# A change to a kernel

A Trainium2 kernel in raw Bass. Each change is traced through the code before it is run; then its result is given, and at the end why.

## The inputs

From the reference program:

~~~python
D_MODEL = 2048
BATCH = 1
SEQ = 256
DEPTH = 2
CHUNK = 64
Q_BLOCK = 128
HEAD_DIM = 128
EPS = 1e-6
NEG = -1e30
A_HEADS = D_MODEL // (2 * HEAD_DIM)
A_LEFT_CHUNKS = 8
A_BAND = (A_LEFT_CHUNKS + 1) * CHUNK
A_REL_CLIP = 128
B_HEADS = D_MODEL // (4 * HEAD_DIM)
B_V_DIM = 2 * HEAD_DIM
C_HEADS = D_MODEL // HEAD_DIM
C_LATENT = D_MODEL // 8
IDX_HEADS = 8
IDX_DIM = 64
IDX_TOPK = 256
T5_BUCKETS = 32
T5_MAX_DIST = 128
T5_HEADS = B_HEADS + C_HEADS
D_FF = ((8 * D_MODEL + 3 * 256 - 1) // (3 * 256)) * 256
A_W = A_HEADS * HEAD_DIM
B_QK_W = B_HEADS * 2 * HEAD_DIM
B_V_W = B_HEADS * B_V_DIM
EVEN_PROJ = 3 * A_W + 2 * B_QK_W + B_V_W
EVEN_MIX = A_W + B_V_W
C_Q_W = C_HEADS * HEAD_DIM
ODD_PROJ = C_Q_W + C_LATENT + IDX_HEADS * IDX_DIM + IDX_DIM + IDX_HEADS
N_EVEN = (DEPTH + 1) // 2
N_ODD = DEPTH // 2
DEPTH_2 = 1
D_MIX = D_MODEL
C_CONV = D_MIX // 2
HEAD_DIM_2 = 64
N_HEADS = (D_MIX - C_CONV) // HEAD_DIM_2
N_KV = 2
GROUP = N_HEADS // N_KV
CONV_WIDTH = 31
def setup_inputs(seed=0):
    out = dict(first_inputs(seed))
    for name, value in second_inputs(seed + 1).items():
        if name != "x":
            out[name + "_2"] = value
    return out
def setup_inputs(seed=0):
    import zlib
    import numpy as np
    out = dict(_drawn_inputs(seed))
    spreads = {}
    factors = {'ffn_norm': 3.153,
     'final_norm': 5.817,
     'b_subln': 3.859,
     'c_kv_norm': 8.0,
     'b_in_2': 8.0,
     'conv_b_2': 25.689,
     'conv_ln_g_2': 3.733,
     'conv_ln_b_2': 29.855,
     'sinks_2': 26.337,
     'b_out_2': 27.392,
     'ln_b_2': 2.885}
    for name, (base, spread) in spreads.items():
        noise = np.random.default_rng([zlib.crc32(name.encode()), seed]).standard_normal(out[name].shape)
        drawn = base * np.exp(spread * noise) if base else spread * noise
        out[name] = __import__('jax').numpy.asarray(drawn.astype(out[name].dtype))
    for name, factor in factors.items():
        out[name] = (out[name] * factor).astype(out[name].dtype)
    return out
~~~

## The kernel

This version passes the check below. Parts that the changes do not touch are left out, as marked.

~~~python
import numpy as np
import concourse.bass as bass
from concourse import mybir
F32, F32R = mybir.dt.float32, mybir.dt.float32r
ACT, ALU = mybir.ActivationFunctionType, mybir.AluOpType
P = 128
D, S, FF = 2048, 256, 5632
KT, FT = D // P, FF // P
NEG = -1e30
LOWEST = -3e38
EPS, LN_EPS = 1e-6, 1e-5
HD = 128
# ... lines 13 to 25 left out
class Seg:
# ... lines 27 to 34 left out
    def first(self, k):
# ... lines 36 to 38 left out
    def group(self, i, k):
        return self.gb + k + self.G * i
    def end(self, i, k):
        return self.ub + self.first(k + 1) + self.U * i
def build(nc, a):
# ... lines 44 to 54 left out
    hs = sb("hs", [P, KT, 2, S], F32R)
# ... lines 56 to 103 left out
    turnb = at("turnb", [P, 4, S], F32, off[0] - 6144)
# ... lines 105 to 124 left out
    PS = nc.alloc_psum_tensor("PS", [P, 2, 512], F32)
# ... lines 126 to 128 left out
    per_use = {"n": {"sq": 8, "D": 6, "A": 2, "hi": 16, "lo": 16, "T": 4},
# ... lines 130 to 155 left out
    s_hi, s_lo = sem("hi"), sem("lo")
    s_mm = sem("mm")
    s_cross, s_drain = sem("cross"), sem("drain")
    def hi(e, u, j):
# ... lines 160 to 163 left out
    def lo(e, u, j):
# ... lines 165 to 167 left out
    def load(e, seg, i, j, src, wide=0):
# ... lines 169 to 178 left out
    def mul_T(e, bank, j, k0, rhs, first, last, tiles=(0, 1)):
        w = ws[j % RING]
        for kk in range(UK):
            for c in tiles:
                wh, wl = (w[:, kk, h, c * P:(c + 1) * P] for h in (0, 1))
                both = rhs[:, k0 + kk].rearrange("p h s -> p (h s)")
                st, end = first and kk == 0, last and kk == UK - 1
# ... lines 186 to 191 left out
    def mul_N(e, bank, j, k0, lhs, first, last):
        w = ws[j % RING]
        for kk in range(UK):
            for b in (0, 1):
                xh, xl = (lhs[:, k0 + kk, h, b * P:(b + 1) * P] for h in (0, 1))
                for n, (x_, h) in enumerate(((xh, 0), (xh, 1), (xl, 0))):
                    ins = e.matmul(PG[:, bank + b, 0:UC], x_, w[:, kk, h, :], start=first and kk == 0 and n == 0,
                                   stop=last and kk == UK - 1 and n == 2)
        return ins
    def mul_W(e, j, k0, lhs, first, last, out, ready=lambda kk: None):
        w = ws[j % RING].rearrange("p (k m) h c -> p k m h c", m=2)
        for kk in (0, 1):
            ready(kk)
            for b in (0, 1):
                xh, xl = (lhs[:, k0 + kk, h, b * P:(b + 1) * P] for h in (0, 1))
                for n, (x_, h) in enumerate(((xh, 0), (xh, 1), (xl, 0))):
                    ins = e.matmul(out[:, b, :], x_, w[:, kk, :, h, :], start=first and kk == 0 and n == 0, stop=last and kk == 1 and n == 2)
        return ins
    def group_pe(e, seg, i, k, mul, hooks={}, h_wait=None, free=None, in_halves=False):
        n = seg.groups[k]
        if free:
            free()
        else:
            e.wait_ge(s_drain, seg.group(i, k) + 1)
        for j in range(n):
            jj = seg.first(k) + j
            if not (in_halves and j == 0):
                e.wait_ge(s_lo, seg.unit(i, jj) + RING + 1)
            if h_wait:
                h_wait(j)
            mul(e, seg.banks[k], jj, j, j == 0, j == n - 1).then_inc(s_mm, 1)
            if j in hooks:
                hooks[j]()
    def group_side(e, seg, i, k, split, drain, hooks={}, more=True):
        n = seg.groups[k]
        for j in range(n):
            jj = seg.first(k) + j
            if ("early", j) in hooks:
                hooks["early", j]()
            late = ("late", j) in hooks
            if j == n - 1 and not late:
                drain(i)
            if more:
                split(e, seg.unit(i, jj) + AHEAD, jj)
            if late:
                hooks["late", j]()
                drain(i)
            if j in hooks:
                hooks[j]()
    def T_mul(rhs):
        return lambda e, bank, jj, j, first, last: mul_T(e, bank, jj, UK * j, rhs, first, last)
    def N_mul(lhs):
        return lambda e, bank, jj, j, first, last: mul_N(e, bank, jj, UK * j, lhs, first, last)
    def W_mul(lhs):
        return lambda e, bank, jj, j, first, last: mul_W(e, jj, 2 * j, lhs, first, last, PG[:, bank:bank + 2])
# ... lines 247 to 256 left out
    gD1 = Seg(1, [22] * 4, [0, 2, 0, 2])
# ... lines 258 to 265 left out
    in_two = [sg.ub + 8 * g + j for sg, p in ((gA, "A"), (gBs, "B")) for g, kind in enumerate(order_of[p]) if kind == "X" for j in range(8)]
# ... lines 267 to 290 left out
    def stream(seg, source, unroll=False, begun=0, wide=0):
        def sp(e):
            def body(i, first=False, last=False):
                for k, n in enumerate(seg.groups):
                    for j in range(n):
                        if not (first and seg.first(k) + j < begun):
                            load(e, seg, i, seg.first(k) + j, source(i, k, j), wide)
# ... lines 298 to 305 left out
    def crossing(e, seg, i, k, m=2):
# ... lines 307 to 309 left out
    def scaled_drain(e, seg, i, k, dst, crossed, n, scale=1.0):
# ... lines 311 to 317 left out
    def x_load(e, c, part=slice(0, QT), name=""):
        at_ = slice(c * QT + part.start, c * QT + part.stop)
# ... lines 320 to 358 left out
    def setup_dve(e):
        rise(e, "dve")
        e.sem_inc(s_drain, 2)
# ... lines 362 to 371 left out
        lo(e, 1, 1)
        slice_lo(e, 0, (2, 3))
        lo(e, 2, 2)
        slice_lo(e, 1)
        lo(e, 3, 3)
        lines_first(e)
    def slice_lo(e, c, tiles=range(4)):
        hs_lo(e, "n0", 0, c, lambda t: stage(2 * c + t // 2)[:, t % 2, :], tiles)
    def slice_hi(e, c, tiles=range(4)):
        hs_hi(e, "n0", 0, c, lambda t: stage(2 * c + t // 2)[:, t % 2, :], tiles)
    def lines_first(e):
# ... lines 383 to 388 left out
        for b, n0 in enumerate(T5_STARTS):
            n1 = T5_STARTS[b + 1] if b < 15 else 256
            e.tensor_copy(lineB[:, P + n0:P + n1], tab[:, b:b + 1].to_broadcast([20, n1 - n0])).then_inc(sem("lines"), 1)
    def lines_second(e):
        w(e, "tabD", 3)
        for b, n0 in enumerate(T5_STARTS):
# ... lines 395 to 422 left out
    def setup_act(e):
        rise(e, "act")
        def table(part, n, at_row, src, name):
            e.dma_start(rows[at_row:at_row + n, part, :], src.rearrange("(t p) -> t p", p=P)).then_inc(sem(name), 16)
# ... lines 427 to 444 left out
        hi(e, 1, 1)
        slice_hi(e, 0, (2, 3))
        hi(e, 2, 2)
        squares(e, "n0", 0)
        slice_hi(e, 1)
        hi(e, 3, 3)
# ... lines 451 to 454 left out
    turned = PS[:].rearrange("p m (t s) -> p (m t) s", t=2)
    junk = cross[:, 0].rearrange("p a s -> p (a s)")
    def squares(e, p, g):
        for b in (0, 1):
            w(e, p + "sq", 2 * g + b)
            e.activation(junk, xr[:, b, 512 * g:512 * (g + 1)], ACT.Square, accum_out=ss[:, b, g:g + 1]).then_inc(sem(p + "sq"), 1)
    def hs_hi(e, p, gain, g, src, tiles=range(4)):
        for t in tiles:
            n = 4 * g + t
            w(e, p + "T", 2 * g + t // 2 + 1 if p == "n0" else g + 1)
            e.activation(hs[:, n, 0, :], src(t), ACT.Copy, scale=gains[:, gain, n:n + 1]).then_inc(sem(p + "hi"), 1)
    def hs_lo(e, p, gain, g, src, tiles=range(4)):
        for t in tiles:
            n = 4 * g + t
            w(e, p + "hi", 4 * g + 2 * (t // 2) + 2)
            e.scalar_tensor_tensor(hs[:, n, 1, :], src(t), gains[:, gain, n:n + 1], hs[:, n, 0, :].bitcast(F32), ALU.mult, ALU.subtract).then_inc(sem(p + "lo"), 1)
    def rows_turn(e, p, g, seg):
        e.wait_ge(s_drain, seg.group(0, g) + 3)
        w(e, p + "lo", 4 * g)
        for t in range(4):
            for b in (0, 1):
                n = 4 * g + t
                ins = e.transpose(turned[:, t, b * P:(b + 1) * P], xr[:, b, n * P:(n + 1) * P], ident[:])
        ins.then_inc(sem(p + "T"), 1)
    def turn_block(e, src, n):
        r, c = 32 * (n // 4), 32 * (n % 4)
        blocks_in = src[r:r + 32].rearrange("p b (t c) -> p b t c", c=P)[:, :, :, c:c + 32]
        blocks_out = turnb[c:c + 32].rearrange("p t (b s) -> p b t s", s=P)[:, :, :, r:r + 32]
        return e.transpose(blocks_out, blocks_in)
    def rows_blocks(e, p, g, part):
        if part[0] == 0:
            w(e, p + "lo", 4 * g)
        for n in part:
# ... lines 488 to 499 stand in the diff
        for r in (2 * c + n for n in part):
            w(e, "xload0a" if r == 0 else f"xload{c}", 32)
            for t in (0, 1):
                for b in (0, 1):
                    ins = e.transpose(stage(r)[:, t, b * P:(b + 1) * P], xr[:, b, (2 * r + t) * P:(2 * r + t + 1) * P], ident[:])
            ins.then_inc(sem("n0T"), 1)
    def keep_busy(e, n):
        for _ in range(n):
            e.transpose(PO[:, 1, 384:512], ident[:], ident[:])
    def setup_pe(e):
        rise(e, "pe")
        e.sem_inc(s_mm, RING)
        w(e, "id", 3)
        keep_busy(e, 10)
        w(e, "rowsA", 16)
        e.transpose(PO[:, 0, 0:KT], rows[0:KT, 0, :], ident[0:KT, 0:KT]).then_inc(sem("tabT"), 1)
        keep_busy(e, 7)
        x_pe(e, 0, (0,))
        keep_busy(e, 8)
    def tables_pe(e):
        w(e, "rowsB", 176)
        e.transpose(PO[:, 0, KT:5 * KT], rows[0:4 * KT, 1, :], ident[0:4 * KT, 0:4 * KT])
        e.transpose(PO[:, 0, 128:202], rows[0:74, 2, :], ident[0:74, 0:74]).then_inc(sem("tabT"), 1)
        w(e, "rowsC", 64)
        for t in range(4):
            ins = e.transpose(PO[:, 1, t * P:(t + 1) * P], nat[:, t, :], ident[:])
        ins.then_inc(sem("tabT"), 1)
    def rstd_a(e, p, src, n, eps, i=0):
        e.tensor_scalar(na[:], src, 1.0 / n, eps, ALU.mult, ALU.add).then_inc(sem(p + "D"), 1)
    def rstd_act(e, p, i=0):
        w(e, p + "D", 5 * i + 1)
# ... lines 531 to 533 left out
    def rstd_b(e, p, i=0):
# ... lines 535 to 539 left out
        for c, f in enumerate(steps):
# ... lines 541 to 547 left out
    def norm_first(e, p):
        w(e, p + "sq", 8)
        e.reduce_sum(tot, ss, axis=mybir.AxisListType.X).then_inc(sem(p + "D"), 1)
        w(e, p + "D", 1)
        e.tensor_scalar(na[:, 0:2], tot, 1.0 / D, EPS, ALU.mult, ALU.add).then_inc(sem(p + "D"), 1)
    def norm_act(e, p):
        w(e, p + "D", 2)
        e.activation(nt[:, 0:2], na[:, 0:2], ACT.Ln).then_inc(sem(p + "A"), 1)
        w(e, p + "A", 1)
        e.activation(ny[:, 0:2], nt[:, 0:2], ACT.Exp, scale=-0.5).then_inc(sem(p + "A"), 1)
    def norm_second(e, p):
        a_, y_, t_ = na[:, 0:2], ny[:, 0:2], nt[:, 0:2]
        w(e, p + "A", 2)
        e.tensor_tensor(t_, a_, y_, ALU.mult).then_inc(sem(p + "D"), 1)
        w(e, p + "D", 3)
        e.tensor_tensor(t_, t_, y_, ALU.mult).then_inc(sem(p + "D"), 1)
        w(e, p + "D", 4)
        e.tensor_scalar(t_, t_, -0.5, 1.5, ALU.mult, ALU.add).then_inc(sem(p + "D"), 1)
        w(e, p + "D", 5)
        e.tensor_tensor(rnT, y_, t_, ALU.mult).then_inc(sem(p + "D"), 1)
        w(e, p + "D", 6)
# ... lines 569 to 580 left out
    def residual(seg, W, lhs, p, gain, unit_wait, pe_hooks={}, act_hooks={}, dve_hooks={}, free=None):
        each = 4 if seg.groups[0] == 8 else 2
        def pe(e):
            for g in range(4):
                group_pe(e, seg, 0, g, W_mul(lhs), {} if g else hooked(e, pe_hooks), unit_wait(e), (lambda: free(e)) if free and g == 0 else None)
        def act(e):
            for g in range(4):
                group_side(e, seg, 0, g, hi, lambda _: None, {16 // each: lambda: rows_hi(e, p, g - 1, gain)} if g else hooked(e, act_hooks))
                e.wait_ge(s_drain, seg.group(0, g) + 3)
                squares(e, p, g)
        def dve(e):
            for g in range(4):
                def drain(_):
                    e.wait_ge(s_mm, seg.end(0, g) + RING)
                    xx = xr[:, :, 512 * g:512 * (g + 1)]
                    q = seg.banks[g]
                    e.tensor_tensor(xx, xx, PG[:, q:q + 2, :], ALU.add).then_inc(s_drain, 1)
                hk = {j: (lambda j=j: rows_blocks(e, p, g - 1, range(each * j, each * (j + 1)))) for j in range(16 // each)}
                hk[16 // each + 1] = lambda: rows_lo(e, p, g - 1, gain)
                group_side(e, seg, 0, g, lo, drain, hk if g else hooked(e, dve_hooks))
        phase(sp=stream(seg, lambda i, k, j: wide_cols(W, j, k * 2 * UC), wide=1), pe=pe, act=act, dve=dve)
    def ffn(p, seg, segd, l, before_seg, norm, own, pn, gain):
        sil = cross[:].rearrange("p a b s -> p a (b s)")
        nat_f = qst[:].rearrange("p a b s -> p a (b s)")
        gates, ups = (PG[:, q:q + 2] for q in seg.banks)
        last = seg.n - 1
        cross_before = {"f0": 0, "f1": 31}[p]
        def gate_free(e, i):
            e.wait_ge(s_cross, cross_before + i + 1)
        def turn(e, i, j):
            if j == 0:
                w(e, p + "u", i + 1)
                w(e, p + "f", i)
            for n in (2 * j, 2 * j + 1):
                ins = turn_block(e, nat_f, n)
            if j == 7:
                ins.then_inc(sem(p + "T"), 1)
        def turn_hi(e, i):
            w(e, p + "T", i + 1)
            e.activation(fs[:, bass.ds(4 * i, 4), 0, :], turnb[:], ACT.Copy).then_inc(sem(p + "fh"), 1)
        def turn_lo(e, i):
            w(e, p + "fh", i + 1)
            e.tensor_tensor(fs[:, bass.ds(4 * i, 4), 1, :], turnb[:], fs[:, bass.ds(4 * i, 4), 0, :].bitcast(F32), ALU.subtract).then_inc(sem(p + "f"), 1)
# ... lines 624 to 631 stand in the diff
        def act(e):
            def body(i, first, last):
                def silu(i):
                    if first:
                        w(e, norm + "D", 6)
                    w(e, p + "u", i)
                    e.wait_ge(s_mm, seg.end(i, 0) + RING)
# ... lines 639 to 645 stand in the diff
            def body(i, first, last):
                def up(i):
                    w(e, p + "T", i)
                    e.wait_ge(s_mm, seg.end(i, 1) + RING)
                    gate_free(e, i)
                    for b in (0, 1):
                        ins = e.scalar_tensor_tensor(nat_f[:, b], ups[:, b, :], rnT[:, b:b + 1], sil[:, b], ALU.mult, ALU.mult)
                        if b == 0:
                            ins.then_inc(s_drain, 1)
# ... lines 655 to 661 stand in the diff
        residual(segd, a["w_down"][l], fs, pn, gain, lambda e: (lambda j: w(e, p + "f", j // 2 + 1)),
                 {}, {8: lambda e: turn_hi(e, last), 9: lambda e: e.preload_act_table_set(LOG_EXP)},
                 {**{j: (lambda e, j=j: turn(e, last, j)) for j in range(8)}, 9: lambda e: turn_lo(e, last)},
                 free=lambda e: gate_free(e, last))
    def scores(e, p, j, q, k, deps=lambda: None):
        deps()
        w(e, p + "pT", j)
        for h in (0, 1):
            e.matmul(PS[:, h, 0:S], q(h, 1), k(h), start=True, stop=True)
            ins = e.matmul(PS[:, h, S:384], q(h, 0), k(h)[:, 0:P], start=True, stop=True)
        ins.then_inc(sem(p + "S"), 1)
    def maxima(e, p, j, m1, m0, init=lambda h: LOWEST, tables=lambda: None):
        tables()
        w(e, p + "S", j + 1)
        w(e, p + "T", j)
        w(e, p + "mw", j)
        n = 130 + "ABCD".index(p)
        e.memset(small[:, n:n + 1], 0.0).then_inc(sem(p + "mw"), 1)
        for h in (0, 1):
            for c, (src, m) in enumerate(((slice(0, S), m1(h)), (slice(S, 384), m0(h)))):
                e.tensor_tensor_reduce(out=ts[:, h, src], in0=PS[:, h, src], in1=m, scale=1.0, scalar=init(h), op0=ALU.add,
                                       op1=ALU.max, accum_out=mx[:, 2 * h + c:2 * h + c + 1]).then_inc(sem(p + "mx"), 1)
        w(e, p + "mx", 4 * j + 4)
        e.tensor_scalar(nmx, mx, -1.0, None, ALU.mult).then_inc(sem(p + "nm"), 1)
    def exps(e, p, j):
        w(e, p + "nm", j + 1)
        for h in (0, 1):
            for c, src in enumerate((slice(0, S), slice(S, 384))):
                n = 2 * h + c
                e.activation(ts[:, h, src], ts[:, h, src], ACT.Exp, bias=nmx[:, n:n + 1], accum_out=sm[:, n:n + 1]).then_inc(sem(p + "e"), 1)
    def norms(e, p, j):
        w(e, p + "e", 4 * j + 4)
        e.reciprocal(rs, sm).then_inc(sem(p + "r"), 1)
        w(e, p + "r", j + 1)
        for h in (0, 1):
            for c, src in enumerate((slice(0, S), slice(S, 384))):
# ... lines 698 to 724 left out
    def even(seg, p, c0):
# ... lines 726 to 732 left out
        def turn_pair(e, pp, j, part):
            x = number(pp, j)
            if part[0] == 0:
                g = [n for n, kind in enumerate(order_of[pp]) if kind == "X"][j]
                e.wait_ge(s_drain, (gA if pp == "A" else gBs).group(0, g) + 3)
            for n in part:
# ... lines 739 to 742 left out
            if part[-1] == 15:
# ... lines 744 to 753 left out
        def soft(e, pp, j):
# ... lines 755 to 760 left out
            for c, src in enumerate((slice(0, S), slice(S, 384))):
# ... lines 762 to 764 left out
            for c, src in enumerate((slice(0, S), slice(S, 384))):
# ... lines 766 to 768 left out
        def V_(e, pp, j):
            sg = gA if pp == "A" else gBs
            e.wait_ge(s_drain, sg.group(0, at_v[pp][j // 2]) + 3)
# ... lines 772 to 808 left out
        def start_hooks(name, e):
            return {k: hooked(e, v) for k, v in {
                "pe": {0: {0: lambda e: x_pe(e, 1), 1: lambda e: (x_pe(e, 2), tables_pe(e)), 3: lambda e: x_pe(e, 3)}, 1: {1: lam_pe}},
                "act": {0: {0: lambda e: squares(e, "n0", 1), 1: lambda e: slice_hi(e, 2), 2: lambda e: squares(e, "n0", 2), 3: lambda e: slice_hi(e, 3),
                            4: lambda e: squares(e, "n0", 3), 5: lambda e: norm_act(e, "n0")}, 1: {2: lam_act}},
                "dve": {0: {1: lambda e: slice_lo(e, 2), 2: lines_second, 3: lambda e: slice_lo(e, 3), 4: lambda e: norm_first(e, "n0"), 5: lambda e: (norm_second(e, "n0"), root_scale(e))},
                        1: {3: lam_dve}}}[name].items()}
        def put(at, g, u, d, f, early=False):
            g, u = g + (u + d) // 8, (u + d) % 8
            u = ("early", u) if early else u
            at[g, u] = (lambda f0=at[g, u]: (f0(), f())) if (g, u) in at else f
        def pair_steps(name, e, at, pp, j, g):
# ... lines 821 to 832 left out
            else:
                for n in range(4):
                    at_g, at_u = (g, n - 1) if n else (g - 1, 7)
                    if at_g >= 0:
                        put(at, at_g, at_u, 0, lambda n=n: turn_pair(e, pp, j, range(4 * n, 4 * n + 4)), early=True)
                put(at, g, 4, 1, lambda: max_(e, pp, j), early=True)
# ... lines 839 to 841 left out
        def norm_steps(name, e, at, j, g, u, later):
# ... lines 843 to 849 left out
            else:
                put(at, g, u, 3, lambda: b_a(e, j), early=True)
                put(at, g, u, 4 + later, lambda: b_on(e, j))
                put(at, g, u, 5 + later, lambda: b_lo(e, j))
        def steps(name, e):
            at = {}
            if not is_b:
                for g, v in start_hooks(name, e).items():
                    at.update({(g, j): f for j, f in v.items()})
                for j, g in enumerate((1, 3, 4)):
                    pair_steps(name, e, at, "A", j, g)
                if name == "dve":
                    put(at, 5, 7, 0, lambda: turn_pair(e, "A", 3, range(4)), early=True)
# ... lines 863 to 866 left out
            for j, g in enumerate((1, 2, 4, 5)):
                pair_steps(name, e, at, "B", j, g)
            return at
        def run(name):
            def f(e):
                at = steps(name, e)
                for g, kind in enumerate(order_of[p]):
                    first = g == 0
                    hk = {j: f_ for (g_, j), f_ in at.items() if g_ == g}
                    if name == "pe":
                        if first and not is_b:
                            def ready(j, kk):
                                if j == 0:
                                    if kk:
                                        x_pe(e, 0, (1,))
                                    e.wait_ge(s_lo if kk else sem("half_lo"), RING + 1 if kk else 1)
                                w(e, "n0lo", 2 * j + kk + 1)
                            def by_tile(e, bank, jj, j, f_, l_):
                                return mul_W(e, jj, 2 * j, hs, f_, l_, PG[:, bank:bank + 2], lambda kk: ready(j, kk))
                            group_pe(e, seg, 0, 0, by_tile, hk, in_halves=True)
                        else:
                            group_pe(e, seg, 0, g, W_mul(hs), hk)
                    elif name == "act":
                        def drain(_):
                            e.wait_ge(s_mm, seg.end(0, g) + RING)
                            pairs_seen = number(p, order_of[p][:g].count("X"))
                            if kind == "X":
                                e.wait_ge(sem("rq"), 1)
                                w(e, "qkT", pairs_seen - 1)
                            for b in (0, 1):
                                out = natqk[:, pairs_seen % 2, b, :] if kind == "X" else vab[:, order_of[p][:g].count("V"), b, :]
                                ins = e.activation(out, PG[:, seg.banks[g] + b, :], ACT.Copy, scale=(column if kind == "X" else rnT)[:, b:b + 1])
                            ins.then_inc(s_drain, 1)
                        group_side(e, seg, 0, g, hi, drain, hk)
                    else:
                        group_side(e, seg, 0, g, lo, lambda _: None, hk)
# ... lines 903 to 919 left out
        def weights(e):
            for g, kind in enumerate(order_of[p]):
# ... lines 922 to 928 left out
        return {"S": S_, "max": max_, "T": T_, "soft": soft, "pt": pt_, "V": V_, "sq": b_sq, "st": b_st, "a": b_a, "on": b_on, "hi": b_hi, "lo": b_lo}
    even(gA, "A", 0)
    f = even(gBs, "B", 3072)
    residual(gEO, a["even_w_out"][0], os_, "n1", 2, lambda e: (lambda j: w(e, "Bos", 2 * j - 6) if j > 3 else w(e, "Aos", j + 1)),
             {0: lambda e: (f["T"](e, "B", 3), f["V"](e, "B", 2)), 1: lambda e: (f["st"](e, 2), f["V"](e, "B", 3)), 2: lambda e: f["st"](e, 3)},
             {0: lambda e: (f["sq"](e, 2), f["pt"](e, "B", 3)), 1: lambda e: (f["sq"](e, 3), rstd_act(e, "B", 2)), 2: lambda e: (f["hi"](e, 2), rstd_act(e, "B", 3)),
              4: lambda e: f["hi"](e, 3)},
             {("early", 1): lambda e: f["a"](e, 2), 1: lambda e: f["on"](e, 2), ("early", 2): lambda e: f["a"](e, 3), 2: lambda e: f["lo"](e, 2),
              3: lambda e: (f["on"](e, 3), f["lo"](e, 3))})
    ffn("f0", gF0, gD0, 0, gEO, "n1", 2, "n2", 1)
# ... lines 939 to 954 left out
    def score(e, h):
        w(e, "kic", 2)
        e.wait_ge(s_drain, gI.group(0, 2 + h // 4) + 3)
# ... lines 958 to 962 left out
        ins.then_inc(sem("is"), 1)
# ... lines 964 to 968 left out
    def add(e, h):
# ... lines 970 to 973 left out
        for c, src in enumerate((slice(0, S), slice(S, 384))):
            wc = wi[:, 8 * (1 - c) + h:8 * (1 - c) + h + 1]
            e.scalar_tensor_tensor(sc[:, src], ts[:, h % 2, src], wc, sc[:, src], ALU.mult, ALU.add).then_inc(sem("isum"), 1)
    def top(e, r):
        if r == 0:
            w(e, "isum", 16)
        for c, src in enumerate((slice(0, S), slice(S, 384))):
            w(e, "tk", 4 * r)
            e.max(out=top8[:, 8 * c:8 * c + 8], in_=sc[:, src]).then_inc(sem("tk"), 1)
        for c, src in enumerate((slice(0, S), slice(S, 384))):
# ... lines 984 to 991 left out
    def idx_pe(e):
        def sel():
            e.wait_ge(s_drain, gI.group(0, 0) + 3)
# ... lines 995 to 999 left out
        group_pe(e, gI, 0, 0, lambda e, buf, jj, j, f, l: mul_T(e, buf, jj, UK * j, hs, f, l, tiles=(0,)),
                 {0: lambda: rows_turn(e, "n2", 3, gD0)}, h_wait=lambda j: w(e, "n2lo", 4 * j + 4))
        group_pe(e, gI, 0, 1, T_mul(hs), {0: lambda: spread_pe(e, "n2"), 1: sel})
        group_pe(e, gI, 0, 2, T_mul(hs), {1: lambda: cst_pe(e)})
        group_pe(e, gI, 0, 3, T_mul(hs), {1: lambda: score(e, 0), 3: lambda: score(e, 2)})
    def idx_act(e):
# ... lines 1006 to 1009 left out
        def square_c():
            e.wait_ge(s_drain, gI.group(0, 1) + 3)
# ... lines 1012 to 1016 left out
        for k in range(4):
            hk = ({("early", 0): lambda: rows_hi(e, "n2", 3, 1), 0: lambda: norm_act(e, "n2")}, {2: kic}, {0: square_c, 2: lambda: rstd_act(e, "c"), 3: c_hi}, {1: lambda: (relu(e, 0), relu(e, 1)), 3: lambda: (relu(e, 2), relu(e, 3))})[k]
# ... lines 1019 to 1022 left out
            group_side(e, gI, 0, k, hi, over, hk)
    def idx_dve(e):
# ... lines 1025 to 1044 left out
        for k in range(4):
            hk = ({("early", 0): lambda: (norm_first(e, "n2"), rows_lo(e, "n2", 3, 1)), 0: lambda: (norm_second(e, "n2"), spread_diag(e, "n2"))}, {0: clear}, {1: c_mean, 2: c_norm},
                  {0: c_lo, 1: lambda: (add(e, 0), add(e, 1)), 2: lambda: block_c(e), 3: lambda: (add(e, 2), add(e, 3))})[k]
            def drain(_):
                if k == 0:
                    spread_copy(e, "n2")
                scaled_drain(e, gI, 0, k, dst[k], 11, k).then_inc(s_drain, 1)
            group_side(e, gI, 0, k, lo, drain, hk)
# ... lines 1053 to 1066 left out
    def u_pe(e):
        def keys(e, bank, jj, j, first, last):
            wk = ws[jj]
            for h in range(4):
                for t in (0, 1):
                    wh, wl = (wk[:, h, m, t * P:(t + 1) * P] for m in (0, 1))
                    xh, xl = (cs[:, t, m, :] for m in (0, 1))
                    for n, (w_, x_) in enumerate(((wh, xh), (wh, xl), (wl, xh))):
                        ins = e.matmul(PG[:, bank + h // 2, (h % 2) * S:(h % 2 + 1) * S], w_, x_, start=t == 0 and n == 0, stop=t == 1 and n == 2)
            return ins
        def values(e, buf, jj, j, first, last):
            wv = ws[jj]
            for b in (0, 1):
                for t in (0, 1):
                    c = slice(t * P, (t + 1) * P)
                    for n, (x_, w_) in enumerate(((0, 0), (0, 1), (1, 0))):
                        ins = e.matmul(PO[:, b, :], cs[:, t, x_, b * P:(b + 1) * P], wv[:, :, w_, c], start=t == 0 and n == 0, stop=t == 1 and n == 2)
            return ins
        def body(i, *_):
            for k in range(4):
                group_pe(e, gU, i, k, values if k % 2 else keys, {0: lambda: score(e, 4 + k)} if i == 0 and k % 2 == 0 else {}, h_wait=lambda j: w(e, "cs", 2))
# ... lines 1088 to 1091 left out
    def u_act(e):
        def body(i, *_):
            for k in range(4):
# ... lines 1095 to 1100 left out
                group_side(e, gU, i, k, hi, drain, {0: lambda: (relu(e, 4 + k), relu(e, 5 + k))} if i == 0 and k % 2 == 0 else {})
        body(0)
        body(1)
    def u_dve(e):
        def body(i, *_):
            for k in range(4):
                def drain(i):
# ... lines 1108 to 1114 left out
                    e.sem_inc(s_drain, 1)
                group_side(e, gU, i, k, lo, drain, {0: lambda: top(e, k)} if i else {0: lambda: (add(e, 4 + k), add(e, 5 + k))} if k % 2 == 0 else {})
# ... lines 1117 to 1120 left out
    def c_S(e, j, par):
        scores(e, "C", j, lambda h, b: qst[:, par, h, b * P:(b + 1) * P], lambda h: kC[:, bass.ds(2 * j + h, 1), :][:, 0, :],
               lambda: e.wait_ge(s_drain, gQ.gb + j + 3))
# ... lines 1124 to 1129 left out
    def c_pool(e):
        w(e, "sel", 2)
        def prepare(j, par):
            w(e, "Cmx", 4 * j)
            for c, (m, s_) in enumerate(((slice(0, S), slice(0, S)), (slice(0, P), slice(S, 384)))):
# ... lines 1135 to 1139 left out
            e.wait_ge(s_drain, gU.group(1, 3) + 3)
            e.tensor_copy(vs[par][:], vC[:, :, bass.ds(UC * j, UC)]).then_inc(sem("Cvs"), 1)
        e.wait_ge(s_drain, gU.group(1, 3) + 3)
# ... lines 1143 to 1146 left out
    def c_hooks(name, e, j, par):
# ... lines 1148 to 1156 left out
        return {("early", 1) if prev is None else 1: lambda: c_max(e, j), ("early", 3): lambda: norms(e, "C", j),
                3: lambda: prev is None or out_lo(e, "C", prev, 2 * prev)}
    def c_run(name):
        def f(e):
            def body(i, first, last):
                for k in (0, 1):
                    j = 2 * i + k - 1
                    hk = c_hooks(name, e, None if first and k == 0 else j, 1 - k)
                    if first and k == 0 and name == "dve":
                        hk = {n: (lambda n=n: (top(e, 4 + n), selection(e) if n == 3 else None)) for n in range(4)}
                    if name == "pe":
                        group_pe(e, gQ, i, k, T_mul(hs), hk)
                    elif name == "act":
                        group_side(e, gQ, i, k, hi, lambda i: crossing(e, gQ, i, k), hk)
                    else:
                        group_side(e, gQ, i, k, lo, lambda i: scaled_drain(e, gQ, i, k, qst[:, k], 19, 4 + 2 * i + k, SCALE).then_inc(s_drain, 1), hk)
            loop(e, 4, body, peel_first=True)
            if name == "pe":
                flips(e, "C", 6)
            elif name == "act":
                flipped(e, "C", 6)
        return f
    phase(sp=stream(gQ, lambda i, k, j: cols(Wo, j, 512 * i + UC * k)), pe=c_run("pe"), act=c_run("act"), dve=c_run("dve"), pool=c_pool)
    residual(gOO, a["odd_w_out"][0], os_, "n3", 3, lambda e: (lambda j: w(e, "Cos", j + 1)),
             {0: lambda e: (c_S(e, 7, 1), c_V(e, 6, 0)), 3: lambda e: flips(e, "C", 7), 4: lambda e: c_V(e, 7, 1)},
             {0: lambda e: out_hi(e, "C", 6, 12), ("early", 1): lambda e: exps(e, "C", 7), 3: lambda e: flipped(e, "C", 7), 4: lambda e: out_hi(e, "C", 7, 14)},
             {0: lambda e: c_max(e, 7), 1: lambda e: out_lo(e, "C", 6, 12), ("early", 2): lambda e: norms(e, "C", 7), ("early", 5): lambda e: out_lo(e, "C", 7, 14)})
    ffn("f1", gF1, gD1, 1, gOO, "n3", 3, "n4", 4)
    W2 = a["w_in_2"][0]
    nat_c = qst[:].rearrange("p a b s -> p a (b s)")
    def convw_dve(e):
        w(e, "bv", 80)
        for c in range(0, P, 32):
            ins = e.transpose(convw[c:c + 32], cwn[:].rearrange("p (t c) -> p t c", c=P)[:, :, c:c + 32])
        ins.then_inc(sem("cw"), 1)
    def prepare2_pool(e):
        e.wait_ge(s_mm, gD1.end(0, 3) + RING)
# ... lines 1194 to 1210 left out
    def rows_out(e, seg, g, m):
        w(e, "gT", 2 * m)
        e.wait_ge(s_mm, seg.end(0, g) + RING)
        e.wait_ge(s_drain, seg.group(0, g) + 2)
# ... lines 1215 to 1217 left out
        ins.then_inc(s_drain, 1)
    def turn_half(e, seg, g, m, h, dst, seen):
        e.wait_ge(s_drain, seg.group(0, g) + 3)
# ... lines 1221 to 1263 left out
        w(e, "cw", 1)
        w(e, "hc", n // 2 + 1)
        w(e, "cv", TAP * (n - 1))
        e.activation(cacc[:, n, :], hc[:, n, 0:S], ACT.Identity, scale=convw[:, n, 0:1], bias=cb[:, n:n + 1]).then_inc(sem("ci"), 1)
        e.activation(cacc2[:, n % 2, :], hc[:, n, 1:1 + S], ACT.Copy, scale=convw[:, n, 1:2]).then_inc(sem("ci"), 1)
    def start_at(e, name, g, j):
        if (name, g, j) in begins:
            tap_start(e, begins[name, g, j])
    def cv_turn(e, i):
        w(e, "n4lo", 16)
        for h in (0, 1):
            turn_half(e, gCv, i, i, h, PSB[h], 2 * i)
    def cv_out(e, i):
        w(e, "p2", 3)
        half_out(e, i, 0, PSB[0], hc[:, 2 * i:2 * i + 2, CONV_W - 1:], bin2[:, 2 * i:2 * i + 2])
        w(e, "hc", i)
        half_out(e, i, 1, PSB[1], kst, bin2[:, 8 + 2 * i:10 + 2 * i], ACT.Sigmoid)
    def cv_mul(e, i):
        w(e, "gE", 2 * i + 2)
        hv = hc[:, 2 * i:2 * i + 2, CONV_W - 1:]
        e.tensor_tensor(hv, hv, kst[:], ALU.mult).then_inc(sem("hc"), 1)
    def row_scale(e):
        w(e, "bv", 80)
        e.activation(rows2[:, 0, :], rows2[:, 0, :], ACT.Copy, scale=ALPHA).then_inc(sem("ga"), 1)
    def x_norm(e, n):
        b, q = n // 4, slice(512 * (n % 4), 512 * (n % 4 + 1))
        w(e, "ga", 1)
        w(e, "n4T", 4)
        e.scalar_tensor_tensor(xr[:, b, q], xr[:, b, q], rnT[:, b:b + 1], rows2[:, 0, q], ALU.mult, ALU.mult).then_inc(sem("xg"), 1)
    def x_bias(e, n):
        b, q = n // 4, slice(512 * (n % 4), 512 * (n % 4 + 1))
        w(e, "xg", n + 1)
# ... lines 1296 to 1306 stand in the diff
            if i == 1:
                hk[4] = lambda: (tap_start(e, 0), tap_start(e, 1))
            def drain(_):
                if i == 0:
                    w(e, "n4D", 6)
                rows_out(e, gCv, i, i)
            group_side(e, gCv, 0, i, hi, drain, hk)
    def cv_dve(e):
        for i in range(4):
            hk = {j: (lambda j=j: taps_at(e, "Cv", i, j)) for j in range(8)}
# ... lines 1317 to 1324 stand in the diff
            group_side(e, gCv, 0, i, lo, lambda _: None, hk)
    phase(sp=stream(gCv, lambda i, k, j: [W2.rearrange("(t p) n -> p t n", p=P)[:, 2 * j:2 * j + 2, 1024 * m + UC * k:1024 * m + UC * (k + 1)] for m in (0, 1)], wide=2), pe=cv_pe, act=cv_act, dve=cv_dve)
    def kv_pe(e):
        group_pe(e, gK2, 0, 0, N_mul(hs), {1: lambda: cv_turn(e, 3)})
    def kv_act(e):
        def drain(_):
            e.wait_ge(s_mm, gK2.end(0, 0) + RING)
            w(e, "hc", 4)
            for b in (0, 1):
                ins = e.activation(kst[:, b, 0:P], PG[:, gK2.banks[0] + b, 0:P], ACT.Copy, scale=rnT[:, b:b + 1])
            ins.then_inc(sem("kr"), 1)
            e.activation(bq[:], bin2[:, 24:32], ACT.Copy, scale=SCALE2).then_inc(sem("bq"), 1)
        hk = {j: (lambda j=j: start_at(e, "K2", 0, j)) for j in range(4)}
        hk[2] = lambda: (cv_out(e, 3), start_at(e, "K2", 0, 2))
        group_side(e, gK2, 0, 0, hi, drain, hk)
    def kv_dve(e):
        def drain(_):
            w(e, "kr", 1)
            e.wait_ge(s_drain, gK2.gb + 2)
            for b in (0, 1):
                ins = e.scalar_tensor_tensor(vst[:, b, 0:P], PG[:, gK2.banks[0] + b, P:UC], rnT[:, b:b + 1], bvrow[:], ALU.mult, ALU.add)
            ins.then_inc(s_drain, 1)
        hk = {j: (lambda j=j: taps_at(e, "K2", 0, j)) for j in range(4)}
        hk[2] = lambda: (cv_mul(e, 3), taps_at(e, "K2", 0, 2))
        group_side(e, gK2, 0, 0, lo, drain, hk)
    phase(sp=stream(gK2, lambda i, k, j: cols(W2, j, 4096)), pe=kv_pe, act=kv_act, dve=kv_dve)
    def k_turn(e):
        w(e, "kr", 1)
        for b in (0, 1):
            ins = e.transpose(PO[:, 0, b * P:(b + 1) * P], kst[:, b, 0:P], ident[:])
        ins.then_inc(sem("kT"), 1)
    def k_out(e):
# ... lines 1357 to 1369 left out
    def q2_pe(e):
        for g in (0, 1):
# ... lines 1372 to 1374 left out
            group_pe(e, gQ2, 0, g, W_mul(hs), hk)
    def q2_act(e):
        for g in (0, 1):
# ... lines 1378 to 1382 left out
            group_side(e, gQ2, 0, g, hi, lambda _: rows_out(e, gQ2, g, 4 + g), hk)
    def q2_dve(e):
        for g in (0, 1):
# ... lines 1386 to 1388 left out
            group_side(e, gQ2, 0, g, lo, lambda _: None, hk)
# ... lines 1390 to 1417 left out
    def d_norm(e, n):
        w(e, "Dr", n + 1)
        for h in (0, 1):
            for c, src in enumerate((slice(0, S), slice(S, 384))):
# ... lines 1422 to 1437 left out
    def d_V(e, n):
# ... lines 1439 to 1441 left out
        e.wait_ge(s_drain, gK2.group(0, 0) + 3)
# ... lines 1443 to 1455 left out
        seg, g = ((gQ2, 1), (gAG, 0), (gAG, 1), (gCG, 0), (gCG, 1))[m - 5]
# ... lines 1457 to 1477 left out
    def gate_run(seg, name_of, n0, m0):
        def pe(e):
            for g in (0, 1):
# ... lines 1481 to 1488 left out
                group_pe(e, seg, 0, g, W_mul(hs), hk)
        def act(e):
            for g in (0, 1):
                hk = {}
                for half in (0, 1):
                    n, j = n0 + 2 * g + half, 4 * half
                    hk["early", j] = lambda n=n: n == 0 or flipped(e, "D", n - 1)
# ... lines 1496 to 1504 left out
                group_side(e, seg, 0, g, hi, lambda _: rows_out(e, seg, g, m0 + g), hk)
        def dve(e):
            for g in (0, 1):
                hk = {}
                for half in (0, 1):
                    n, j = n0 + 2 * g + half, 4 * half
                    hk[j] = lambda j=j: taps_at(e, name_of, g, j)
                    hk["early", j + 1] = lambda n=n: d_max(e, n)
                    hk[j + 1] = lambda j=j: taps_at(e, name_of, g, j + 1)
                    hk["early", j + 2] = lambda n=n: d_sum(e, n)
# ... lines 1515 to 1522 left out
                group_side(e, seg, 0, g, lo, lambda _: None, hk)
# ... lines 1524 to 1606 left out
    so_act.update({14: lambda e: row_squares(e, 0), 17: lambda e: row_squares(e, 1), 25: lambda e: row_squares(e, 2)})
    def tail_pool(e):
        e.wait_ge(s_mm, gCG.end(0, 1) + RING)
        for n_, name in enumerate(("ln_g_2", "ln_b_2")):
# ... lines 1611 to 1617 left out
    def row_squares(e, g):
        w(e, "rec", 1)
        for b in (0, 1):
            w(e, "part", 2 * g + b + 1)
# ... lines 1622 to 1628 left out
    so_dve.update({18: lambda e: row_gain(e, 0), 20: lambda e: row_gain(e, 1), 27: lambda e: row_gain(e, 2)})
# ... lines 1630 to 1634 left out
    def so_run(name):
        def f(e):
            def add_dve(k, end):
                e.wait_ge(s_mm, end + RING)
                g, q = 2 * i + k, gSO.banks[k]
                if g == 0:
                    e.wait_ge(s_drain, gSO.gb + 2)
                for b in (0, 1):
                    v = xr[:, b, g * 2 * UC:(g + 1) * 2 * UC]
                    e.tensor_tensor_reduce(out=v, in0=v, in1=PG[:, q + b, :], scale=1.0, scalar=0.0, op0=ALU.add, op1=ALU.add,
                                           accum_out=parts[:, b, g:g + 1]).then_inc(sem("part"), 1)
                w(e, "part", 2 * g + 2)
                e.sem_inc(s_drain, 1)
                if g == 0:
                    e.tensor_scalar(away, parts[:, :, 0], -1.0 / 512, None, ALU.mult).then_inc(sem("rec"), 1)
            for i in range(2):
                for jj in range(16):
                    u = gSO.unit(i, jj)
                    k, n = so_first(i, jj)
                    rows = order[n]
                    ends = last_of.get(jj) if i == 0 else k if n == 7 else None
                    if name == "pe":
                        if n == 0:
                            e.wait_ge(s_drain, gSO.group(i, k) + 1)
                        e.wait_ge(s_lo, u + RING + 1)
                        w(e, "y", (3, 4, 5, 6, 1, 1, 2, 2)[rows])
                        mul_W(e, jj, 2 * rows, os_, n == 0, n == 7, PG[:, gSO.banks[k]:gSO.banks[k] + 2]).then_inc(s_mm, 1)
                        if u - gSO.ub in so_pe:
                            so_pe[u - gSO.ub](e)
                        continue
                    if ends is not None:
                        if name == "dve":
                            add_dve(ends, u + 1)
                    if name == "dve" and u - gSO.ub in so_early:
                        so_early[u - gSO.ub](e)
                    if u + AHEAD < TOTAL:
                        (hi if name == "act" else lo)(e, u + AHEAD, jj)
                    at_unit = (so_act if name == "act" else so_dve).get(u - gSO.ub)
                    if at_unit:
                        at_unit(e)
# ... lines 1675 to 1697 left out
    def ln_dve(e):
        w(e, "part", 8)
# ... lines 1700 to 1724 left out
        for c, f in enumerate(steps):
# ... lines 1726 to 1780 left out
~~~

## The check

Each version is built for the chip and then run in the instruction-level simulator with its race detector on. The run must end, and the outputs must be finite and agree with the reference within bounds. A version can fail by a data race, a semaphore race, a deadlock, NaN or inf, wrong values, a read of memory that it has not written, or a refusal by the build. The simulator fills memory that was never written with NaN and refuses most reads of bytes that still belong to an earlier tile.

## Change 1, to the kernel above

~~~diff
--- before.py
+++ after.py
@@ -488,12 +488,14 @@
             ins = turn_block(e, xr[:, :, 512 * g:512 * (g + 1)], n)
         if part[-1] == 15:
             ins.then_inc(sem(p + "T"), 1)
-    def rows_src(g):
-        return (lambda t: turnb[:, t, :]) if g < 3 else (lambda t: turned[:, t, :])
+    def rows_src(p, g):
+        return (lambda t: turned[:, t, :]) if p == "n2" and g == 3 else (lambda t: turnb[:, t, :])
     def rows_hi(e, p, g, gain):
-        hs_hi(e, p, gain, g, rows_src(g))
+        hs_hi(e, p, gain, g, rows_src(p, g))
     def rows_lo(e, p, g, gain):
-        hs_lo(e, p, gain, g, rows_src(g))
+        hs_lo(e, p, gain, g, rows_src(p, g))
+    def last_rows(e, p, part):
+        return {("early", j): (lambda c=c: rows_blocks(e, p, 3, c)) for j, c in enumerate(part)}
     def x_pe(e, c, part=(0, 1)):
         if c > 1:
             w(e, "n0lo", 4 * (c - 1))
@@ -624,8 +626,7 @@
         def pe(e):
             def body(i, first, last):
                 for k in (0, 1):
-                    hk = {1: lambda: rows_turn(e, norm, 3, before_seg)} if first and k == 0 else {}
-                    group_pe(e, seg, i, k, W_mul(hs), hk,
+                    group_pe(e, seg, i, k, W_mul(hs), {},
                              (lambda j: w(e, norm + "lo", 2 * j + 2)) if first and k == 0 else None,
                              None if first or k else lambda: gate_free(e, i - 1))
             loop(e, seg.n, body, peel_first=True)
@@ -639,7 +640,7 @@
                     for b in (0, 1):
                         ins = e.activation(sil[:, b], gates[:, b, :], ACT.Silu, scale=rnT[:, b:b + 1])
                     ins.then_inc(s_cross, 1)
-                group_side(e, seg, i, 0, hi, silu, {0: lambda: norm_act(e, norm), 1: lambda: rows_hi(e, norm, 3, own)} if first else {})
+                group_side(e, seg, i, 0, hi, silu, {1: lambda: norm_act(e, norm), 3: lambda: rows_hi(e, norm, 3, own)} if first else {})
                 group_side(e, seg, i, 1, hi, lambda i: None, {} if first else {0: lambda: turn_hi(e, i - 1)})
             loop(e, seg.n, body, peel_first=True)
         def dve(e):
@@ -655,7 +656,7 @@
                     ins.then_inc(sem(p + "u"), 1)
                     w(e, p + "u", i + 1)
                     e.sem_inc(s_drain, 1)
-                group_side(e, seg, i, 0, lo, lambda i: None, {0: lambda: norm_first(e, norm), 1: lambda: norm_second(e, norm), 2: lambda: rows_lo(e, norm, 3, own)} if first else {j: (lambda j=j: turn(e, i - 1, j)) for j in range(8)})
+                group_side(e, seg, i, 0, lo, lambda i: None, {**last_rows(e, norm, (range(5), range(5, 10), range(10, 16))), 0: lambda: norm_first(e, norm), 2: lambda: norm_second(e, norm), 3: lambda: rows_lo(e, norm, 3, own)} if first else {j: (lambda j=j: turn(e, i - 1, j)) for j in range(8)})
                 group_side(e, seg, i, 1, lo, up, {} if first else {1: lambda: turn_lo(e, i - 1)})
             loop(e, seg.n, body, peel_first=True)
         phase(sp=stream(seg, lambda i, k, j: wide_cols(a["w_up" if k else "w_gate"][l], j, 2 * i * UC), wide=1), pe=pe, act=act, dve=dve)
@@ -1296,11 +1297,11 @@
         e.tensor_tensor(xr[:, b, q], xr[:, b, q], rows2[:, 1, q], ALU.add).then_inc(sem("xg"), 1)
     def cv_pe(e):
         for i in range(4):
-            hk = {1: lambda: cv_turn(e, i - 1)} if i else {1: lambda: rows_turn(e, "n4", 3, gD1)}
+            hk = {1: lambda: cv_turn(e, i - 1)} if i else {}
             group_pe(e, gCv, 0, i, W_mul(hs), hk, h_wait=None if i else lambda j: w(e, "n4lo", 2 * j + 2))
     def cv_act(e):
         for i in range(4):
-            hk = {0: lambda: norm_act(e, "n4"), 1: lambda: rows_hi(e, "n4", 3, 4), 3: lambda: row_scale(e)}
+            hk = {1: lambda: norm_act(e, "n4"), 3: lambda: rows_hi(e, "n4", 3, 4), 4: lambda: row_scale(e)}
             if i:
                 hk = {j: (lambda j=j: start_at(e, "Cv", i, j)) for j in range(8)}
                 hk[2] = lambda: (cv_out(e, i - 1), start_at(e, "Cv", i, 2))
@@ -1317,8 +1318,9 @@
             if i:
                 hk[3] = lambda: (cv_mul(e, i - 1), taps_at(e, "Cv", i, 3))
             if i == 0:
-                hk = {0: lambda: norm_first(e, "n4"), 1: lambda: norm_second(e, "n4"), 2: lambda: rows_lo(e, "n4", 3, 4), 3: lambda: convw_dve(e)}
-                hk.update({j: (lambda j=j: (x_norm(e, 2 * j - 8), x_norm(e, 2 * j - 7))) for j in range(4, 8)})
+                hk = {0: lambda: norm_first(e, "n4"), 2: lambda: norm_second(e, "n4"), 3: lambda: rows_lo(e, "n4", 3, 4), 4: lambda: convw_dve(e)}
+                hk.update(last_rows(e, "n4", (range(5), range(5, 10), range(10, 16))))
+                hk.update({j: (lambda j=j: [x_norm(e, n) for n in range(3 * j - 15, min(3 * j - 12, 8))]) for j in range(5, 8)})
             if i == 1:
                 hk.update({j: (lambda j=j: (x_bias(e, 2 * j), x_bias(e, 2 * j + 1))) for j in range(3)})
                 hk[3] = lambda: (cv_mul(e, 0), x_bias(e, 6), x_bias(e, 7))
~~~

### Trace

1. Hunks in order.
   - `rows_src(p, g)` returns `turned` (PSUM `PS`) only for "n2", g = 3, and `turnb` (SBUF) otherwise. `last_rows` builds ("early", j) hooks calling `rows_blocks(e, p, 3, c)`.
   - `ffn` PE: the `rows_turn(e, norm, 3, before_seg)` hook goes.
   - `ffn` ACT: `norm_act` moves from hook 0 to 1, `rows_hi` from 1 to 3.
   - `ffn` DVE: blocks 0-4, 5-9 and 10-15 run at early 0, 1, 2; `norm_second` moves to 2 and `rows_lo` to 3.
   - `cv_pe`, `cv_act` and `cv_dve` get the same for "n4", with `row_scale` at 4, `convw_dve` at 4 and `x_norm` at 5 to 7.

2. Source selection. `ffn` is called with "n1" and "n3", and the conv phase uses "n4". All three now read `turnb` for g = 3. `idx_pe` keeps `rows_turn(e, "n2", 3, gD0)`, and `rows_src("n2", 3)` still gives `turned`. Each consumer matches its producer.

3. Counts on T. `hs_hi` waits `w(e, p + "T", g + 1)`, which is 4 for g = 3. `rows_blocks` increments only if `part[-1] == 15`, so parts ending at 4 and 9 add nothing and range(10, 16) adds one. Three from the residual plus one is 4. `last_rows` binds `c=c`, so there is no late-binding fault.

4. Can the first group hang? DVE hook 0 `norm_first` needs sq 8, which ACT raised at the end of the residual. ACT hook 1 needs D 2 from DVE hook 0. DVE hook 2 needs A 2 from ACT hook 1. ACT hook 3 needs T 4 from DVE early 2. DVE hook 3 `rows_lo` needs hi 14 and 16 from ACT hook 3. PE unit j waits lo 2j + 2: unit 5 needs 12, already reached, and unit 6 needs 14, raised by DVE hook 3. PE can therefore free ring slots through unit 5 while the sides are at unit 3. No cycle shows.

5. `turnb` reuse. At g = 3 `rows_blocks` runs `w(e, p + "lo", 4 * g)`, that is 12, before part 0. Each `hs_lo` waits for the matching "hi", so lo 12 covers the ACT and DVE reads of chunk 2. Afterwards `turn(e, 0, 0)` waits u 1. That increment comes from `up`, later on DVE than `rows_lo` of chunk 3, which itself waited hi 16. The FFN reuse closes. In the conv phase, whether anything loaded by `prepare2_pool` shares bytes with `turnb` depends on omitted lines; no finding rests on it.

6. What did the removed PE block carry? `rows_turn` held `e.wait_ge(s_drain, seg.group(0, g) + 3)`, the order between the residual's write of `xr` and its transpose. The replacement holds only the wait for lo 12. Which instruction orders the chunk-3 write of `xr` before `turn_block` reads it?
   - Writer: DVE, residual group 3, last unit: `e.tensor_tensor(xx, xx, PG[:, q:q + 2, :], ALU.add).then_inc(s_drain, 1)`.
   - Next on DVE in `group_side`: `split` for that unit, i.e. one `lo` call. Then the next phase's ("early", 0) hook, before any split of its own.
   - Reader: `turn_block(e, xr[:, :, 512 * g:512 * (g + 1)], n)` for n = 0..4, columns 1536 to 2047, the bytes just written.

7. Does lo 12 cover that write? In the residual, `rows_lo(e, p, 2, gain)` sits at hook `16 // each + 1`: 5 for groups of 8, 9 for gD1's groups of 22. The drain is at unit 7 or 21. Lo 12 is thus reached before the drain, so its wait says nothing about the add.

8. How do chunks 0 to 2 stay ordered with the same function? After group g, ACT runs `e.wait_ge(s_drain, seg.group(0, g) + 3)` and `squares`, and only then the hi of group g + 1, unit 0. DVE calls `rows_blocks(g)` at plain hook 0, after its split of that unit. The body of `lo` is omitted; if it waits for the matching hi, as a low part computed from the high part requires, that wait carries the drain through ACT. The new early 0 comes before the first such split. The lo preceding it pairs with a hi that ACT issues before its wait on the last drain, so nothing is carried. Early 1 and 2 come after split 0 and are covered; blocks 0 to 4 are not.

9. Is DVE queue order enough by itself? The Trainium skill's VectorE page says the drain between ops does not make a same-engine read-after-write safe, and asks for a semaphore. It also reports that one intervening DVE op removed the stale read it measured, and a lo does intervene, so silicon might return right values. The kernel nevertheless guards its own engine: `w(e, p + "sq", 2 * g + b)` before reuse of `junk` in `squares` on ACT, `w(e, p + "D", ...)` between the steps of `norm_second`, `w(e, "xg", n + 1)` before `x_bias`, `w(e, p + "u", i + 1)` before `turn`. The `memset` in `maxima` waits for the previous "mw" although many DVE ops lie between. That pattern suits a checker that wants completion shown even with work between. No such evidence of completion exists for the chunk-3 add.

10. The conv phase repeats this: gD1's last add, one lo, then early 0 with `rows_blocks(e, "n4", 3, range(5))`. Whether `phase` or `loop` inserts a wait is in omitted lines. The prefetch `seg.unit(i, jj) + AHEAD` running across segments speaks against a full barrier there.

11. Remaining places. `x_norm` indices: j = 5 gives 0-2, j = 6 gives 3-5, j = 7 gives 6-7, all eight once. It waits "ga" 1 (ACT hook 4) and n4T 4 before overwriting `xr`, now raised after the last DVE transpose. `norm_second` at hook 2 ends with D 6, before `x_norm` reads `rnT`. `convw_dve` at hook 4 of i = 0 precedes the taps started at i = 1. ACT's drain waits n4D 6 at unit 7, reached after DVE hook 2. `cv_turn` still waits n4lo 16. These close.

12. Operand legality: `turn_block` already runs on DVE over `xr` and `turnb` for g = 0..2, and g = 3 changes only the free offset. `hs_hi` and `hs_lo` read SBUF instead of PSUM with the same shapes, which is legal for both engines.

13. Weighing. Counts, deadlock and reuse of `turnb` close on the printed lines. The fault left is the early-0 transpose of `xr` chunk 3: the removed PE transpose waited on `s_drain`, its DVE replacement does not, and it runs ahead of the split that could carry that order. It is present in the n1 case, met first, and again for n3 and n4. The forecast is a data race on `xr`; the doubt is whether the checker accepts DVE order with a lo between, or whether an omitted line holds a wait.

Verdict before the run: it fails with a data race (chance of passing: 36 in 100).

### Result

The version failed with a data race.

~~~text
RaceCondition: Single-core race (core 0)
READ(x_49) without proper synchronization with prior op WRITE(x_49) which is DVE instruction #553, but this READ is only synchronized with DVE instructions through #551.
Prior Instruction I-5395 : DVE TensorTensor wait:S[mm]>=132 out=[dt.float32@x_49_set+1536:[[4096, 128], [2048, 2], [1, 512]]] in=[dt.float32@x_49_set+1536:[[4096, 128], [2048, 2], [1, 512]], dt.float32@PG_set+1024:[[2048, 128], [1, 1024]]] op=AluOpType.add  update:S[drain]++1
Current Instruction I-5399 : DVE StreamTranspose wait:S[n_lo]>=28 out=[dt.float32@turnb_96_set:[[1024, 32], [128, 2], [256, 4], [1, 32]]] in=[dt.float32@x_49_set+1536:[[4096, 32], [2048, 2], [128, 4], [1, 32]]] 
~~~

## Trying a fix

Steps 6 to 8 found it: writer #553 (I-5395, `S[mm]>=132`, columns from +1536) is the chunk-3 add; reader I-5399 is `turn_block` behind `S[n_lo]>=28`, which proves DVE only through #551. The dropped `s_drain` wait must return before block 0, for "n1", "n3" and "n4" alike.

~~~diff
--- before.py
+++ after.py
@@ -495,6 +495,10 @@
     def rows_lo(e, p, g, gain):
         hs_lo(e, p, gain, g, rows_src(p, g))
-    def last_rows(e, p, part):
-        return {("early", j): (lambda c=c: rows_blocks(e, p, 3, c)) for j, c in enumerate(part)}
+    def last_rows(e, p, seg, part):
+        def blocks(c):
+            if c[0] == 0:
+                e.wait_ge(s_drain, seg.group(0, 3) + 3)
+            rows_blocks(e, p, 3, c)
+        return {("early", j): (lambda c=c: blocks(c)) for j, c in enumerate(part)}
     def x_pe(e, c, part=(0, 1)):
         if c > 1:
@@ -657,5 +661,5 @@
                     w(e, p + "u", i + 1)
                     e.sem_inc(s_drain, 1)
-                group_side(e, seg, i, 0, lo, lambda i: None, {**last_rows(e, norm, (range(5), range(5, 10), range(10, 16))), 0: lambda: norm_first(e, norm), 2: lambda: norm_second(e, norm), 3: lambda: rows_lo(e, norm, 3, own)} if first else {j: (lambda j=j: turn(e, i - 1, j)) for j in range(8)})
+                group_side(e, seg, i, 0, lo, lambda i: None, {**last_rows(e, norm, before_seg, (range(5), range(5, 10), range(10, 16))), 0: lambda: norm_first(e, norm), 2: lambda: norm_second(e, norm), 3: lambda: rows_lo(e, norm, 3, own)} if first else {j: (lambda j=j: turn(e, i - 1, j)) for j in range(8)})
                 group_side(e, seg, i, 1, lo, up, {} if first else {1: lambda: turn_lo(e, i - 1)})
             loop(e, seg.n, body, peel_first=True)
@@ -1320,5 +1324,5 @@
             if i == 0:
                 hk = {0: lambda: norm_first(e, "n4"), 2: lambda: norm_second(e, "n4"), 3: lambda: rows_lo(e, "n4", 3, 4), 4: lambda: convw_dve(e)}
-                hk.update(last_rows(e, "n4", (range(5), range(5, 10), range(10, 16))))
+                hk.update(last_rows(e, "n4", gD1, (range(5), range(5, 10), range(10, 16))))
                 hk.update({j: (lambda j=j: [x_norm(e, n) for n in range(3 * j - 15, min(3 * j - 12, 8))]) for j in range(5, 8)})
             if i == 1:
~~~

The wait for `seg.group(0, 3) + 3` is the count that `rows_turn` used, and the add that raises it stands earlier in the DVE queue, so it adds no cycle. Later blocks follow it in order. Later `s_drain` increments come after the wait. The remaining risk is a hidden fault in the conv phase: a load of `prepare2_pool` may share bytes with `turnb`, which is now used later; its lines are left out. Chance of passing: 77 in 100.

The patched version passed the check.

The run confirms that the wait closes the race and that the check finds no second fault behind it; the patched version was not run on a chip. The patch is a cure and keeps the whole change: DVE only holds block 0 until the chunk-3 add has completed. The forecast's worry about `prepare2_pool` was a guess at left-out lines, and the run showed no such race. The waits for "n3" and "n4" were not tested alone.

## Why change 1 failed

The rule behind the message: a DVE read of bytes that an earlier DVE op wrote needs a wait or an explicit drain showing that write complete. Before the change, the wait on `s_drain` for `seg.group(0, g) + 3` in `rows_turn` protected the chunk-3 read, and the add itself makes the increment that it counts.

The chip is unsettled. The Trainium skill's VectorE page says program order does not make such a read safe, yet one intervening DVE op removed the stale reads it measured, and a `lo` likely intervenes.

The trace in hindsight. Steps 6 to 8 decided it. Step 8's covering of early 1 and 2 rested on the omitted body of `lo`, but printed lines also carry it: hook 0's `norm_first` waits sq 8, which ACT raises after waiting on the last drain. Step 10's doubt about a wait in `phase` is settled for n1, since no such wait carried the add. Step 9's doubt is settled too: the checker does not accept DVE order with work between. The n3 and n4 repeats were not reached in the failing run; the patched version waits in both.

To carry over. When an operation moves to the engine that wrote its input, as this transpose moved from PE to DVE, check that the removed block's completion wait moves with it or that another wait carries the same order. A count that it waits on instead must be one that is reached only once the write has completed, since the VectorE page denies that program order protects such a read.
